# Two-layer decoder forward pass: retention, MLP, latent attention, MLP

A Trainium2 kernel in Tile, and a series of changes to it. Each change is traced through the code, then its result is given.

The kernel runs 256 tokens through a retention layer, an MLP, a latent-attention layer and a second MLP, unrolled in Python, with a residual kept in `x_home` in DRAM. In the products with weights, each fp32 operand is split into a high and a low F32R part, and TensorE sums three products of the parts; `gemm_pair` multiplies 2x2 blocks, using seven products instead of eight for the blocks that `kinds` marks, whose operand sums `with_sums` has formed. `sync` loads weight chunks into `raw`, ScalarE and VectorE split them into `wh` and `wl`, and VectorE, ScalarE and `gpsimd` handle norms, rotations and residual adds. A Python queue with a clock decides where in the code each follow-up step is issued: `later(n, fn)` places it n chunks on, and `tick`, `need` or a direct `run_first` runs it. Tile derives the semaphores from the reads and writes of each tile, and every tag has a fixed number of slots, such as 14 for `f2k`, 24 for `act` and 2 for `tp`.

## The inputs

The reference program's inputs, by name, type and shape:

~~~text
x: float32 [1, 256, 2048]
positions: int32 [1, 256]
norm_mix: float32 [2, 2048]
norm_mlp: float32 [2, 2048]
ret_w_in: float32 [1, 2048, 12288]
ret_w_out: float32 [1, 4096, 2048]
kv_norm_in: float32 [2048]
mla_w_kv_down: float32 [2048, 576]
mla_kv_norm: float32 [512]
mla_w_kv_up: float32 [512, 4096]
mla_k_nope_norm: float32 [128]
mla_k_pe_norm: float32 [64]
mla_w_dq: float32 [1, 2048, 1536]
mla_q_norm: float32 [1, 1536]
mla_w_uq: float32 [1, 1536, 3072]
mla_q_nope_norm: float32 [1, 128]
mla_q_pe_norm: float32 [1, 64]
mla_w_o: float32 [1, 2048, 2048]
mlp_w1: float32 [2, 2048, 8192]
mlp_w2: float32 [2, 8192, 2048]
~~~

## The kernel

This version passes the check below. Parts that the changes do not touch are left out, as marked.

~~~python
import itertools
import math
from contextlib import ExitStack
import numpy as np
import concourse.bass as bass
import concourse.tile as tile
from concourse import mybir
from concourse._compat import with_exitstack
F32 = mybir.dt.float32
F32R = mybir.dt.float32r
BF16 = mybir.dt.bfloat16
I32 = mybir.dt.int32
AF = mybir.ActivationFunctionType
ALU = mybir.AluOpType
AX = mybir.AxisListType
PSUM = bass.MemoryType.PSUM
class Firsts:
    def __init__(self, pairs):
        self.pairs = pairs
    def __len__(self):
        return len(self.pairs)
    def __getitem__(self, i):
        return self.pairs[i][0]
P = 128
NT = 2
S = NT * P
D = 2048
KD = D // P
NB = 4
EPS = 1e-6
RH, RDK, RDV = 8, 256, 512
NOPE, ROPE, MV, KVR, QR = 128, 64, 128, 512, 1536
KV_NBS, Q_NB = (320, 256), 384
GROUPS = (4, 4, 4, 4)
SEVEN = (3, 5, 7)
QUERY, FOUR = (3, 4, 6, 7), (3, 5, 6, 7)
PI = math.pi
G_MIX0, G_MLP0, G_KV, G_MIX1, G_MLP1 = 0, 16, 32, 48, 64
G_CKV, G_CQ, G_KN, G_QN, G_ALL = 80, 84, 96, 97, 98
C_INVR, C_INVM, C_MASK, C_ID, C_ALL = 0, 128, 160, 544, 672
MAGIC = 1.5 * 2.0**23
MAGIC_HI = 1.5 * 2.0**35
def _pi_parts():
    two_pi = 2 * PI
    c1 = round(two_pi * 2**9) / 2**9
    c2 = round((two_pi - c1) * 2**23) / 2**23
    return c1, c2, two_pi - c1 - c2
@with_exitstack
def yoco(ctx: ExitStack, tc: tile.TileContext, a):
    nc = tc.nc
    pool = ctx.enter_context(tc.tile_pool(name="sb", bufs=1))
    psum = ctx.enter_context(tc.tile_pool(name="ps", bufs=1, space=PSUM))
    def f2k(shape, name, dtype=F32):
        return pool.tile([P, *shape], dtype, tag="f2k", bufs=14, name=name)
    def small(w, name):
        return pool.tile([P, w], F32, tag="small", bufs=36, name=name)
    def shaped(t, shape):
        v = t[:, : math.prod(shape)]
        return v.rearrange("p (a b) -> p a b", a=shape[0]) if len(shape) == 2 else v
    def bank(tag, shape, name):
        t = psum.tile([P, 512], F32, tag=tag, bufs=4 if tag == "acc" else 2, name=name)
        return shaped(t, shape)
    def two_banks(name):
        return psum.tile([P, 2, 512], F32, tag="at", bufs=1, name=name)
    def act_tile(name, dtype=F32R):
        return pool.tile([P, 2, 2, S], dtype, tag="act", bufs=24, name=name)
    queue = []
    clock, count = [0], itertools.count()
    def later(n, fn):
        queue.append((clock[0] + n, next(count), fn))
    def run_first():
        i = min(range(len(queue)), key=lambda i: queue[i][:2])
        due, _, fn = queue.pop(i)
        fn()
    def tick():
        clock[0] += 1
        while queue and min(q[0] for q in queue) <= clock[0]:
            run_first()
    def need(items, n):
        while len(items) < n:
            run_first()
    gains = pool.tile([P, G_ALL], F32, name="gains")
    cst = pool.tile([P, C_ALL], F32, name="cst")
    pos_i = pool.tile([P, NT], I32, name="pos_i")
    gpe = pool.tile([P, 2 * ROPE], F32, name="gpe")
# ... lines 86 to 88 left out
    neg_half = pool.tile([P, 16], F32, name="neg_half")
# ... lines 90 to 92 left out
    dram = ctx.enter_context(tc.tile_pool(name="dr", bufs=1, space=bass.MemoryType.DRAM))
    x_home = [[dram.tile([P, 512], F32, name=f"xh_{t}_{b}") for b in range(NB)] for t in range(NT)]
    x = [[None] * NB for t in range(NT)]
    def x_tiles(name):
        def bring(b):
            both = act_tile(f"x_{name}{b}", F32)
            for t in range(NT):
                x[t][b] = both[:, t].rearrange("p i s -> p (i s)")
                nc.gpsimd.dma_start(x[t][b], x_home[t][b])
        for b in range(NB):
            later(2 * b, lambda b=b: bring(b))
    def to_home(c, p):
        for j in range(2):
            for t in range(NT):
                for part in c[t][j]:
                    nc.gpsimd.dma_start(x_home[t][2 * p + j], part, accum_op=ALU.add)
    def into_x(done, c, p):
        for j in range(2):
            later(2 * j, lambda j=j: done(2 * p + j, [c[t][j] for t in range(NT)]))
    def gain(col):
        return gains[:, col : col + 1]
    def rstd(total, n, w, name):
        m = small(w, f"{name}_m")
        nc.gpsimd.tensor_scalar(m, total, 1.0 / n, EPS, op0=ALU.mult, op1=ALU.add)
        r = small(w, f"{name}_r")
        nc.gpsimd.tensor_tensor(r, m, neg_half[:, :w], op=ALU.pow)
        return r
    def rstds(total, sizes, name):
        w = total.free_size()
        m, r = small(w, f"{name}_m"), small(w, f"{name}_r")
        view = m.rearrange("p (t i h) -> p t i h", t=NT, i=len(sizes))
        for i, n in enumerate(sizes):
            nc.vector.tensor_scalar(view[:, :, i], total[:, :, i], 1.0 / n, EPS, op0=ALU.mult, op1=ALU.add)
        nc.gpsimd.tensor_tensor(r, m, neg_half[:, :w], op=ALU.pow)
        return r.rearrange("p (t i h) -> p t i h", t=NT, i=len(sizes))
    def square_sum(src, acc, name):
        junk = pool.tile([P, 512], BF16, tag="junk", bufs=1, name=f"{name}_sq")
        nc.scalar.activation(junk[:, : src.free_size()], src, AF.Square, accum_out=acc)
    def split(h, l, src, scale=None):
        if scale is None:
            nc.scalar.copy(h, src)
            return nc.vector.tensor_tensor(l, src, h.bitcast(F32), op=ALU.subtract)
        nc.scalar.activation(h, src, AF.Copy, scale=scale)
        return nc.vector.scalar_tensor_tensor(
            l, src, scale, h.bitcast(F32), op0=ALU.mult, op1=ALU.subtract
        )
    def split_act(v, src, scales=(None, None)):
        if scales == (None, None):
            split(v[:, :, 0], v[:, :, 1], src)
        else:
            for j in range(2):
                split(v[:, j, 0], v[:, j, 1], src[:, j], scales[j])
    def transposed(srcs, name):
        tp = bank("tp", [2, S], name)
        for j in range(2):
            for t in range(NT):
                nc.tensor.transpose(tp[:, j, t * P : (t + 1) * P], srcs(t, j), ident)
        return tp
    def stream(w, chunk, cols, name, use, done=None, before=None):
        raw = pool.tile([P, 2048], F32, tag="raw", bufs=3, name=f"{name}_raw")
        if before is None:
            nc.sync.dma_start(raw[:, :cols], w[chunk])
        n = cols // 2
        for half in range(2):
            wh = pool.tile([P, 1024], F32R, tag="wh", bufs=5, name=f"{name}_wh{half}")
            wl = pool.tile([P, 1024], F32R, tag="wl", bufs=5, name=f"{name}_wl{half}")
            cuts = 1
            if before is not None:
                cuts = 1 if half else 2
                m = n // cuts
                for i in range(cuts):
                    lo = half * n + i * m
                    nc.sync.dma_start(raw[:, lo : lo + m], w[chunk][:, lo : lo + m])
                    if i == 0:
                        before(half)
            m = n // cuts
            for i in range(cuts):
                lo = half * n + i * m
                split(wh[:, i * m : (i + 1) * m], wl[:, i * m : (i + 1) * m], raw[:, lo : lo + m])
            use(half, wh, wl)
        if done is not None:
            queue.append((clock[0] + 1, -1, done))
        tick()
    def piece(w, chunk, acc, act, g, nk, nb, name, before=None, done=None):
        if before is None:
            need(act, 2 * g + 2)
        def use(half, wh, wl):
            for j in range(2):
                k = g * 4 + half * 2 + j
                rh, rl = (v[:, j * nb : (j + 1) * nb] for v in (wh, wl))
                for t in range(NT):
                    ah, al = (act[k // 2][:, j, i, t * P : (t + 1) * P] for i in range(2))
                    nc.tensor.matmul(acc[t], ah, rh, start=k == 0, stop=False)
                    nc.tensor.matmul(acc[t], ah, rl, start=False, stop=False)
                    nc.tensor.matmul(acc[t], al, rh, start=False, stop=k == nk - 1)
        stream(
            w, chunk, 4 * nb, f"{name}{g}", use, done and (lambda: done(acc)),
            before and (lambda half: before(2 * g + half)),
        )
    def gemm_t(w, chunk0, act, nk, name, done):
        acc = accs(512, name)
        n = nk // 8
        for g in range(n):
            need(act, 4 * g + 4)
            def use(half, wh, wl):
                for j in range(4):
                    k = g * 8 + half * 4 + j
                    a = act[k // 2][:, k % 2]
                    for f in range(2):
                        cols = slice(j * 256 + f * P, j * 256 + (f + 1) * P)
                        def low():
                            nc.tensor.matmul(acc[f][:, 0:S], wl[:, cols], a[:, 0], start=False, stop=False)
                        if k > 0:
                            low()
                        nc.tensor.matmul(
                            acc[f], wh[:, cols], a.rearrange("p i s -> p (i s)"), start=k == 0, stop=k == nk - 1
                        )
                        if k == 0:
                            low()
            stream(w, chunk0 + g, 2048, f"{name}{g}", use, (lambda: done(acc)) if g == n - 1 else None)
    def queued_behind(ins, before):
        tc.add_manual_dep(
            ins.ins, before.ins.name,
            mybir.DependencyInfo(mybir.DependencyClass.NoSync, mybir.DependencyReason.DATA), reason="order",
        )
    def quad(w, chunk, x, mm, name):
        raw = pool.tile([P, 2048], F32, tag="raw", bufs=3, name=f"{name}_raw")
        nc.sync.dma_start(raw, w[chunk])
        v, more = x
        def a(t, k):
            return [v[:, k, i, t * P : (t + 1) * P] for i in range(2)]
        def s(n):
            return [more[:, n // 2, i, n % 2 * P : (n % 2 + 1) * P] for i in range(2)]
        def parts(src, n, part, after=None):
            wh = pool.tile([P, 1024], F32R, tag="wh", bufs=5, name=f"{name}_wh{part}")
            wl = pool.tile([P, 1024], F32R, tag="wl", bufs=5, name=f"{name}_wl{part}")
            low = split(wh[:, : n * 512], wl[:, : n * 512], src)
            if after is not None:
                queued_behind(low, after)
            return [[i[:, j * 512 : (j + 1) * 512] for i in (wh, wl)] for j in range(n)]
        if more is None:
            b11, b22 = parts(raw[:, 0:1024], 2, 0)
            mm("c11", a(0, 0), b11)
            mm("c21", a(1, 0), b11)
            mm("c12", a(0, 1), b22)
            mm("c22", a(1, 1), b22)
            b12, b21 = parts(raw[:, 1024:], 2, 1)
            mm("c12", a(0, 0), b12)
            mm("c22", a(1, 0), b12)
            mm("c11", a(0, 1), b21)
            mm("c21", a(1, 1), b21)
            return
        u = [pool.tile([P, 2, 512], F32, tag="us", bufs=2, name=f"{name}_u{i}") for i in range(2)]
        nc.vector.tensor_tensor(
            u[0], raw[:, 0:1024].rearrange("p (i n) -> p i n", i=2),
            raw[:, 1024:1536].unsqueeze(1).to_broadcast([P, 2, 512]), op=ALU.add,
        )
        nc.vector.tensor_tensor(u[1][:, 0], u[0][:, 0], raw[:, 512:1024], op=ALU.add)
        summed_up = nc.vector.tensor_tensor(u[1][:, 1], u[1][:, 0], raw[:, 1536:], op=ALU.add)
        b11, b22 = parts(raw[:, 0:1024], 2, 0, summed_up)
        mm("p1", a(0, 0), b11)
        mm("c12", s(3), b22)
        (b21,) = parts(raw[:, 1536:], 1, 1, summed_up)
        mm("c11", a(0, 1), b21)
        u2, u4 = parts(u[1].rearrange("p i n -> p (i n)"), 2, 2)
        mm("c21", a(1, 1), u4)
        mm("p6", s(2), u2)
        u1, u3 = parts(u[0].rearrange("p i n -> p (i n)"), 2, 3)
        mm("p5", s(1), u1)
        mm("p7", s(0), u3)
    def gemm_pair(w, chunk0, act, kinds, name, done):
        made = {}
        total, count = {}, {}
        for seven in kinds:
            for key in ("c11", "c12", "c21"):
                total[key] = total.get(key, 0) + (1 if seven else 2)
            for key in ("p1", "p5", "p6", "p7") if seven else ("c22", "c22"):
                total[key] = total.get(key, 0) + 1
        def get(key):
            if key not in made:
                if key in ("p6", "p7"):
                    both = two_banks(f"{name}_p67")
                    made["p6"], made["p7"] = both[:, 0], both[:, 1]
                else:
                    made[key] = bank("tp" if key[0] == "p" else "acc", [512], f"{name}_{key}")
            return made[key]
        def mm(key, lhs, rhs):
            dst, n = get(key), count.get(key, 0)
            count[key] = n + 1
            (ah, al), (bh, bl) = lhs, rhs
            nc.tensor.matmul(dst, ah, bh, start=n == 0, stop=False)
            nc.tensor.matmul(dst, ah, bl, start=False, stop=False)
            nc.tensor.matmul(dst, al, bh, start=False, stop=n == total[key] - 1)
        for i in range(len(kinds)):
            need(act, i + 1)
            v, more = act[i]
            quad(w, chunk0 + i, (v, more if kinds[i] else None), mm, f"{name}{i}")
            if i == len(kinds) - 1:
                queue.append((clock[0] + 1, -1, lambda: pair_out(made, name, done)))
            tick()
    def pair_out(c, name, done):
# ... lines 294 to 300 left out
        def rest():
            nc.vector.tensor_tensor(v, o["p5"], v, op=ALU.subtract)
            nc.vector.tensor_tensor(o["p5"], o["p5"], u, op=ALU.subtract)
            done([[(o["c11"], o["p1"]), (o["c12"], v)], [(o["c21"], u), (o["c22"], o["p5"])]])
        later(1, rest)
    def summed(c):
        for row in c:
            for block in row:
                nc.vector.tensor_tensor(block[0], block[0], block[1], op=ALU.add)
        return [[block[0] for block in row] for row in c]
    def with_sums(blocks, name):
        blocks = blocks.rearrange("p j (t n) -> p (j t) n", t=NT)
        sums = f2k([4, P], f"{name}_sum")
        nc.vector.tensor_tensor(sums[:, 0:2], blocks[:, 0:2], blocks[:, 1:4:2], op=ALU.subtract)
        nc.vector.tensor_tensor(sums[:, 2], sums[:, 1], blocks[:, 0], op=ALU.subtract)
        nc.vector.tensor_tensor(sums[:, 3], blocks[:, 2], sums[:, 2], op=ALU.add)
        more = act_tile(f"{name}_more")
        split_act(more, sums.rearrange("p (j t) n -> p j (t n)", j=2))
        return more
    def accs(nb, name):
        return [bank("acc", [nb], f"{name}_acc{t}") for t in range(NT)]
    def gemm(w, chunk0, act, nk, nb, name, done, before=None):
        acc = accs(nb, name)
        n = nk // 4
        for g in range(n - 1):
            piece(w, chunk0 + g, acc, act, g, nk, nb, name, before)
        last_piece(w, chunk0, acc, act, nk, nb, name, done, before)
    def last_piece(w, chunk0, acc, act, nk, nb, name, done, before=None):
        g = nk // 4 - 1
        piece(w, chunk0 + g, acc, act, g, nk, nb, name, before, done)
    def gemm_blocks(w, chunk_of, w_pair, act, nk, name, done):
        n = nk // 4
        parts = Firsts(act)
        first = [accs(512, f"{name}{b}") for b in range(2)]
        for b in range(2):
            for g in range(n - 1):
                need(act, 2 * g + 2)
                piece(w, chunk_of(b) + g, first[b], parts, g, nk, 512, f"{name}{b}")
        for b in range(2):
            need(act, 2 * n)
            last_piece(w, chunk_of(b), first[b], parts, nk, 512, f"{name}{b}", lambda acc, b=b: done(b, acc))
        gemm_pair(w_pair, 0, act, [k in FOUR for k in range(8)], f"{name}p", lambda c: into_x(done, c, 1))
    def x_block_t(blocks, b, g0s, outs, name, sums):
        for k2 in range(2):
            tp = transposed(
                lambda t, j: blocks[t][:, (2 * k2 + j) * P : (2 * k2 + j + 1) * P], f"{name}_tp{b}{k2}"
            )
            for g0, out in zip(g0s, outs):
# ... lines 349 to 359 left out
                else:
                    split_act(v, tp, scales)
                    out.append((v, None))
    def x_rstd(ss, name):
        r = []
        for t in range(NT):
            tot = small(1, f"{name}_tot{t}")
            nc.vector.reduce_sum(tot, ss[t], axis=AX.X)
            r.append(rstd(tot, D, 1, f"{name}{t}"))
        return r
    def add_to_x(acc, b, ss, name):
        for t in range(NT):
            for part in acc[t] if isinstance(acc[t], tuple) else (acc[t],):
                nc.vector.tensor_tensor(x[t][b], part, x[t][b], op=ALU.add)
            if ss is not None:
                square_sum(x[t][b], ss[t][:, b : b + 1], f"{name}_{t}{b}")
    def into_next(ss, g0s, outs, r, name, sums=()):
        def done(b, acc):
            add_to_x(acc, b, ss, name)
            blocks = [x[t][b] for t in range(NT)]
            for t in range(NT):
                nc.gpsimd.dma_start(x_home[t][b], blocks[t])
            later(1, lambda: x_block_t(blocks, b, g0s, outs, name, sums))
            if b == NB - 1:
                r.extend(x_rstd(ss, name))
        return done
    c1, c2, c3 = _pi_parts()
    pos_f = pool.tile([P, NT], F32, name="pos_f")
    def sincos(inv, w, name):
        n = NT * w
        def f2k(shape, name):
            return shaped(act_tile(name, F32).rearrange("p j i s -> p (j i s)"), shape)
# ... lines 392 to 405 left out
        part = f2k([2, n], f"{name}_part")
        def less(dst, src, kk, c):
            nc.gpsimd.tensor_scalar(part, kk, c, None, op0=ALU.mult)
            nc.gpsimd.tensor_tensor(dst, src, part, op=ALU.subtract)
# ... lines 410 to 419 left out
        def finish(zero):
            sc = f2k([2, n], f"{name}_sc")
            nc.scalar.activation(sc, r, AF.Sin, bias=zero)
            return sc.rearrange("p i (t w) -> p i t w", t=NT)
        return finish
    scale = (NOPE + ROPE) ** -0.5
    rope_tab = pool.tile([P, 2, S], F32, name="rope_tab")
    pe_tabs = [[pool.tile([P, 2, ROPE], F32, name=f"petab{t}{i}") for i in range(2)] for t in range(NT)]
    gqn = pool.tile([P, 1], F32, name="gqn")
    def mla_tables():
        sm = mla_sc[0](no_turn[0])
        for t in range(NT):
            for i, s in ((0, 1.0), (1, scale)):
                tab = pe_tabs[t][i]
                g = gpe[:, i * ROPE : (i + 1) * ROPE]
                for half in range(2):
                    cols = slice(half * 32, half * 32 + 32)
                    other = slice(32 - half * 32, 64 - half * 32)
                    nc.vector.scalar_tensor_tensor(
                        tab[:, 0, cols], sm[:, 1, t], s, g[:, cols], op0=ALU.mult, op1=ALU.mult
                    )
                    nc.vector.scalar_tensor_tensor(
                        tab[:, 1, cols], sm[:, 0, t], s * (2 * half - 1), g[:, other], op0=ALU.mult, op1=ALU.mult
                    )
    def ret_tables():
        nc.vector.tensor_copy(pos_f, pos_i)
        ret_sc.append(sincos(cst[:, C_INVR : C_INVR + 128], 128, "tr"))
    def scale_tables():
        r0.extend(x_rstd(ss0, "n0"))
        zero = small(1, "no_turn")
        nc.gpsimd.tensor_scalar(zero, r0[1], 0.0, None, op0=ALU.mult)
        no_turn.append(zero)
        sc = ret_sc[0](zero)
        scaled = f2k([2, NT, P], "tr_scaled")
        for t in range(NT):
            nc.vector.tensor_scalar(scaled[:, :, t], sc[:, :, t], r0[t], None, op0=ALU.mult)
        def turn():
            nc.scalar.copy(rope_tab, transposed(lambda t, j: scaled[:, j, t], "tr_tp"))
        later(2, turn)
    act0, sums0, r0, ret_sc, mla_sc, no_turn = [], [], [], [], [], []
    def first_inputs(c):
        t = f2k([2, S], f"x0t_{c}")
        nc.sync.dma_start(t, a["xt"][:, 2 * c : 2 * c + 2, :])
        v = act_tile(f"a0_{c}")
        split_act(v, t, [gain(G_MIX0 + 2 * c + j) for j in range(2)])
        act0.append(v)
        sums0.append(None)
        if c in FOUR:
            def sum_up():
                again = f2k([2, S], f"x0s_{c}")
                nc.sync.dma_start(again, a["xt"][:, 2 * c : 2 * c + 2, :])
                for j in range(2):
                    nc.scalar.activation(again[:, j], again[:, j], AF.Copy, scale=gain(G_MIX0 + 2 * c + j))
                sums0[c] = with_sums(again, f"a0s_{c}")
            later(9 + c, sum_up)
    ss0 = [small(NB, f"ss0_{t}") for t in range(NT)]
    def x_in(t, b):
        return a["x"][t * P : (t + 1) * P, b * 512 : (b + 1) * 512]
    def load_x(b):
        for t in range(NT):
            x0 = f2k([512], f"x0_{t}{b}")
            nc.sync.dma_start(x0, x_in(t, b))
            square_sum(x0, ss0[t][:, b : b + 1], f"n0_{t}{b}")
            nc.gpsimd.dma_start(x_home[t][b], x0)
    def start(half):
        first_inputs(half)
        if half == 3:
            nc.sync.dma_start(pos_i, a["pos"])
            nc.sync.dma_start(cst, a["cst"])
            nc.sync.dma_start(gpe, a["gpe"])
        if half == 5:
            ret_tables()
        if half == 7:
            for b in range(NB):
                later(2 + b, lambda b=b: load_x(b))
            later(6, scale_tables)
            later(12, lambda: mla_sc.append(sincos(cst[:, C_INVM : C_INVM + 32], 32, "tm")))
            later(20, mla_tables)
    def ret_rope(acc, out, name, wait):
        u = f2k([2, S], f"{name}_u")
        for i in range(2):
            nc.scalar.copy(u[:, i], acc[i][:, S:])
            nc.vector.tensor_tensor(u[:, i], acc[i][:, 0:S], u[:, i], op=ALU.add)
        def rotate():
            q = f2k([2, S], f"{name}_q")
            v = f2k([2, S], f"{name}_v")
            cos = rope_tab[:, 1].unsqueeze(1).to_broadcast([P, 2, S])
            nc.vector.tensor_tensor(q, u, cos, op=ALU.mult)
            for i in range(2):
                nc.vector.tensor_tensor(v[:, i], u[:, 1 - i], rope_tab[:, 0], op=ALU.mult)
            nc.vector.tensor_tensor(q[:, 0], q[:, 0], v[:, 0], op=ALU.subtract)
            nc.vector.tensor_tensor(q[:, 1], q[:, 1], v[:, 1], op=ALU.add)
            out.append(q)
        later(wait, rotate)
    def ret_scores(h, qk, out):
        dec = f2k([S], f"dec{h}")
        nc.sync.dma_start(dec, a["decay"][h])
        def go():
# ... lines 518 to 523 left out
            st = f2k([3 * P], f"st{h}")
            nc.vector.tensor_tensor(st[:, 0:S], sc[:, 0:S], dec, op=ALU.mult)
            nc.vector.tensor_tensor(st[:, S:], sc[:, S:], dec[:, 0:P], op=ALU.mult)
            sh = f2k([3 * P], f"sh{h}", F32R)
            sl = f2k([3 * P], f"sl{h}", F32R)
            split(sh, sl, st)
            out.extend((sh, sl))
        return go
    def ret_out(h, s, v, gate, y_act):
# ... lines 533 to 542 left out
        for t in range(NT):
            so = small(1, f"so{h}{t}")
            square_sum(o[:, t], so, f"o{h}{t}")
            ro = rstd(so, RDV, 1, f"o{h}{t}")
            y = f2k([512], f"y{h}{t}")
            nc.vector.scalar_tensor_tensor(y, o[:, t], ro, gate[t], op0=ALU.mult, op1=ALU.mult)
            ys.append(y)
        def turn():
            for k2 in range(2):
                tp = transposed(lambda t, j: ys[t][:, (2 * k2 + j) * P : (2 * k2 + j + 1) * P], f"ytp{h}{k2}")
                yt = act_tile(f"y{h}{k2}")
                more = None
                if len(y_act) in (SEVEN if h < RH // 2 else SEVEN[1:]):
                    u = f2k([2, S], f"yu{h}{k2}")
                    nc.scalar.copy(u, tp)
                    split_act(yt, u)
                    more = with_sums(u, f"y{h}{k2}")
                else:
                    split_act(yt, tp)
                y_act.append((yt, more))
        later(2, turn)
    ss = [small(NB, f"ss1_{t}") for t in range(NT)]
    act, r = [], []
    into_n1 = into_next(ss, [G_MLP0], [act], r, "n1", SEVEN)
    halves = [[], []]
    def ret_projected(h, qk, gate, v, s):
        wait = 0 if h else 8
        def keyed(acc):
            ret_rope(acc, qk, f"rk{h}", max(wait - 4, 0))
            later(max(wait - 4, 0) + (2 if h else 1), ret_scores(h, qk, s))
        gemm_t(a["ret_w_qk"], h * 2, act0, KD, f"rq{h}", lambda acc: ret_rope(acc, qk, f"rq{h}", max(wait - 2, 0)))
        gemm_t(a["ret_w_qk"], (RH + h) * 2, act0, KD, f"rk{h}", keyed)
    def ret_valued(src, h, s, v, gate):
        for t in range(NT):
            vh = f2k([512], f"vh{h}{t}", F32R)
            vl = f2k([512], f"vl{h}{t}", F32R)
            split(vh, vl, src[t], r0[t])
            v.append((vh, vl))
        later(1, lambda: ret_out(h, s, v, gate, halves[h // 4]))
    def ret_out_half(i):
        w = a["ret_w_out"]
        if i:
            x_tiles("ro")
        for p in range(2):
            first = SEVEN[1:] if i else SEVEN
            def done(c, p=p):
                into_x(into_n1, c, p) if i else to_home(c, p)
            gemm_pair(w, p * 16 + 8 * i, halves[i], [k in first for k in range(8)], f"ro{i}{p}", done)
    for h in range(RH):
        qk, gate, v, s = [], [], [], []
        if h == 0:
            def gated(acc, gate=gate):
                src = [f2k([512], f"gate_raw{t}") for t in range(NT)]
                for t in range(NT):
                    nc.scalar.copy(src[t], acc[t])
                def silu():
                    for t in range(NT):
                        g = f2k([512], f"gate0{t}")
                        nc.scalar.activation(g, src[t], AF.Silu, scale=r0[t])
                        gate.append(g)
                later(8, silu)
            gemm(a["ret_w_gv0"], 0, act0, KD, 512, "rg0", gated, start)
            ret_projected(h, qk, gate, v, s)
            gemm(
                a["ret_w_gv0"], 4, act0, KD, 512, "rv0",
                lambda acc, v=v, s=s, gate=gate: ret_valued(acc, 0, s, v, gate),
            )
            continue
        def paired(c, h=h, gate=gate, v=v, s=s):
            c = summed(c)
            for t in range(NT):
                nc.scalar.activation(c[t][0], c[t][0], AF.Silu, scale=r0[t])
                gate.append(c[t][0])
            ret_valued([c[t][1] for t in range(NT)], h, s, v, gate)
        ret_projected(h, qk, gate, v, s)
        if h == RH // 2:
            ret_out_half(0)
        need(r0, NT)
        while None in [sums0[k] for k in FOUR]:
            run_first()
        gemm_pair(a["ret_w_gv"], (h - 1) * 8, list(zip(act0, sums0)), [k in FOUR for k in range(8)], f"rp{h}", paired)
    ret_out_half(1)
    def mlp(layer, act, r, done):
        w1, w2 = a[f"mlp_w1_{layer}"], a[f"mlp_w2_{layer}"]
        f0 = 0
        for gi, nf in enumerate(GROUPS):
            hid, blocks = [], []
            kinds = [i in FOUR for i in range(2 * nf)]
            last = gi == len(GROUPS) - 1
            def up(c, p, hid=hid, blocks=blocks):
                need(r, NT)
                c = summed(c)
                for t in range(NT):
                    for i in range(2):
                        nc.scalar.activation(c[t][i], c[t][i], AF.Relu, scale=r[t])
                def turn(i):
                    for q in (2 * i, 2 * i + 1):
                        name = f"hid{layer}_{p}{q}"
                        tp = transposed(
                            lambda t, j: c[t][q // 2][:, (q % 2 * 2 + j) * P : (q % 2 * 2 + j + 1) * P], f"{name}_tp"
                        )
                        u = f2k([2, S], f"{name}_u")
                        nc.scalar.activation(u, tp, AF.Square)
                        v = act_tile(name)
                        split_act(v, u)
                        blocks.append((v, with_sums(u, name) if len(blocks) in FOUR else None))
                        hid.append(v)
                later(0, lambda: turn(0))
                later(1, lambda: turn(1))
            for p in range(f0 // 2, (f0 + nf) // 2):
                seven = SEVEN if p else SEVEN[1:]
                gemm_pair(
                    w1, p * 8, act, [i in seven for i in range(8)], f"u{layer}_{p}", lambda c, p=p, up=up: up(c, p)
                )
            if last:
                x_tiles(f"mlp{layer}")
            for p in range(2):
                if last and p:
                    for b in (2, 3):
                        need(hid, 2 * nf)
                        gemm(
                            a[f"mlp_w2t_{layer}"], (b - 2) * nf, hid, 4 * nf, 512, f"d{layer}_{gi}{b}",
                            lambda acc, b=b: done(b, acc),
                        )
                    continue
                def add(c, p=p, last=last):
                    into_x(done, c, p) if last else to_home(c, p)
                gemm_pair(w2, p * 32 + 2 * f0, blocks, kinds, f"d{layer}_{gi}{p}", add)
            f0 += nf
    ss = [small(NB, f"ss2_{t}") for t in range(NT)]
    act_kv, act_q, r2 = [], [], []
    mlp(0, act, r, into_next(ss, [G_KV, G_MIX1], [act_kv, act_q], r2, "n2", QUERY))
    need(r2, 2)
    def pe_rope(dst, u, src, t, i, heads):
        def tab(j, lo, n):
            return pe_tabs[t][i][:, j, lo : lo + n].unsqueeze(1).to_broadcast([P, heads, n])
        nc.vector.tensor_tensor(dst, src, tab(0, 0, 64), op=ALU.mult)
        nc.vector.tensor_tensor(u[:, :, 0:32], src[:, :, 32:64], tab(1, 0, 32), op=ALU.mult)
        nc.vector.tensor_tensor(u[:, :, 32:64], src[:, :, 0:32], tab(1, 32, 32), op=ALU.mult)
        nc.vector.tensor_tensor(dst, dst, u, op=ALU.add)
    down = [[], []]
    sck = [small(2, f"sck{t}") for t in range(NT)]
    rc, ckv = [], []
    kpe_t = pool.tile([P, 2, S], F32R, name="kpe_t")
    def downed(acc, b):
        for t in range(NT):
            d = f2k([KV_NBS[b]], f"down{t}{b}")
            nc.scalar.activation(d, acc[t], AF.Copy, scale=r2[t])
            down[t].append(d)
            square_sum(d[:, 0:S], sck[t][:, b : b + 1], f"ck{t}{b}")
# ... lines 693 to 712 left out
        def turn():
            tp = transposed(lambda t, j: kps[t][:, j].rearrange("p h c -> p (h c)"), "kpe_tp")
            nc.scalar.copy(kpe_t, tp)
            for k2 in range(2):
                tp = transposed(lambda t, j: down[t][k2][:, j * P : (j + 1) * P], f"ckvtp{k2}")
                v = act_tile(f"ckv{k2}")
                split_act(v, tp, [gain(G_CKV + 2 * k2 + j) for j in range(2)])
                ckv.append(v)
# ... lines 721 to 736 left out
        def turn():
            for k2 in range(2):
                tp = transposed(lambda t, j: cqb[t][:, (2 * k2 + j) * P : (2 * k2 + j + 1) * P], f"cqtp{b}{k2}")
                v = act_tile(f"cq{b}{k2}")
                split_act(v, tp, [gain(G_CQ + b * 4 + 2 * k2 + j) for j in range(2)])
                cq.append(v)
        later(1, turn)
    def queried_pair(c):
        c = summed(c)
        for j in range(2):
            queried([c[t][j] for t in range(NT)], j)
# ... lines 748 to 771 left out
        def turn():
            tp = transposed(lambda t, j: kr[t][:, 1, j], f"kntp{b}")
            kt = act_tile(f"kt{b}")
            split(kt[:, 0], kt[:, 1], tp, gain(G_KN))
            k_t.append(kt)
# ... lines 777 to 809 left out
        def turn():
            tp = transposed(lambda t, j: qr[t][0][:, j, 0:NOPE], f"qntp{b}")
            raw = f2k([2, S], f"qt{b}")
            nc.scalar.activation(raw, tp, AF.Copy, scale=gqn)
            qt = [f2k([2, S], f"qt{b}{i}", F32R) for i in range(2)]
            split(qt[0], qt[1], raw)
            tp = transposed(lambda t, j: qr[t][1][:, j].rearrange("p i c -> p (i c)"), f"qptp{b}")
            qpe = f2k([2, S], f"qpe{b}", F32R)
            nc.scalar.copy(qpe, tp)
            later(3, lambda: score(b, qt, qpe))
        later(3, turn)
    def score(b, qt, qpe):
# ... lines 822 to 855 left out
        def turn():
            pt = []
            for hh in range(2):
                tp = bank("tp", [3 * P], f"ptp{b}{hh}")
                for i, src in enumerate((p[0][:, hh], p[1][:, hh, 0:P], p[1][:, hh, P:])):
                    nc.tensor.transpose(tp[:, i * P : (i + 1) * P], src, ident)
                o = f2k([3 * P], f"pt{b}{hh}")
                nc.scalar.copy(o, tp)
                pt.append(o)
            later(2, lambda: values(b, pt))
        later(3, turn)
    def values(b, pt):
        o = bank("tp", [2, S], f"ao{b}")
# ... lines 869 to 871 left out
        v = act_tile(f"ot{b}")
        if b in FOUR:
            u = f2k([2, S], f"ou{b}")
            nc.scalar.copy(u, o)
            split_act(v, u)
            o_act.append((v, with_sums(u, f"ot{b}")))
        else:
            split_act(v, o)
            o_act.append((v, None))
    for b in range(8):
        gemm(a["mla_w_uq"], b * 3, cq, 12, Q_NB, f"uq{b}", lambda acc, b=b: query(acc, b))
    ss = [small(NB, f"ss3_{t}") for t in range(NT)]
    act, r = [], []
    x_tiles("wo")
    gemm_blocks(
        a["mla_w_o"], lambda b: b * 4, a["mla_w_op"], o_act, KD, "wo", into_next(ss, [G_MLP1], [act], r, "n3", SEVEN)
    )
    def finish(b, acc):
        add_to_x(acc, b, None, "")
        for t in range(NT):
            nc.sync.dma_start(a["out"][t * P : (t + 1) * P, b * 512 : (b + 1) * 512], x[t][b])
    mlp(1, act, r, finish)
    while queue:
        run_first()
def _chunks(w, nb, kb=4):
    k, n = w.shape
    w = w.reshape(k // (kb * P), kb, P, n // nb, nb).transpose(3, 0, 2, 1, 4)
    return np.ascontiguousarray(w).reshape(-1, P, kb * nb)
def _quads(w):
    k, n = w.shape
    w = w.reshape(k // 256, 2, P, n // 1024, 2, 512).transpose(3, 0, 2, 1, 4, 5)
    w = np.stack([w[:, :, :, 0, 0], w[:, :, :, 1, 1], w[:, :, :, 0, 1], w[:, :, :, 1, 0]], axis=3)
    return np.ascontiguousarray(w).reshape(-1, P, 2048)
# ... lines 905 to 921 left out
def kernel(**inputs):
# ... lines 923 to 926 left out
    def cols(v):
        return v.reshape(-1, P).T
# ... lines 929 to 937 left out
    gv = np.stack(
        [w_in[:, -RH * RDV :].reshape(D, RH, RDV), w_in[:, 2 * RH * RDK : -RH * RDV].reshape(D, RH, RDV)], axis=2
    )
    arrays = {
        "x": x,
        "xt": x.T.reshape(KD, P, S).transpose(1, 0, 2),
        "pos": g["positions"].reshape(NT, P).T,
        "gains": gains,
        "gpe": np.broadcast_to(gpe, (P, 2 * ROPE)),
        "cst": cst,
        "decay": dec,
        "ret_w_qk": _chunks(w_in[:, : 2 * RH * RDK], RDK, 8),
        "ret_w_gv0": _chunks(gv[:, 0].reshape(D, 2 * RDV), RDV),
        "ret_w_gv": _quads(gv[:, 1:].reshape(D, (RH - 1) * 2 * RDV)),
        "ret_w_out": _quads(g["ret_w_out"][0]),
        "mla_w_kv_up": _chunks(g["mla_w_kv_up"], 512),
        "mla_w_dq": _chunks(g["mla_w_dq"][0], 512),
        "mla_w_dqp": _quads(g["mla_w_dq"][0][:, :1024]),
        "mla_w_uq": _chunks(g["mla_w_uq"][0], Q_NB),
        "mla_w_o": _chunks(g["mla_w_o"][0][:, :1024], 512),
        "mla_w_op": _quads(g["mla_w_o"][0][:, 1024:]),
    }
    down = g["mla_w_kv_down"]
    arrays["mla_w_kv_down_0"] = _chunks(np.concatenate([down[:, :256], down[:, 512:]], axis=1), KV_NBS[0])
    arrays["mla_w_kv_down_1"] = _chunks(down[:, 256:512], KV_NBS[1])
    for i in range(2):
        arrays[f"mlp_w1_{i}"] = _quads(g["mlp_w1"][i])
        arrays[f"mlp_w2_{i}"] = _quads(g["mlp_w2"][i])
        arrays[f"mlp_w2t_{i}"] = _chunks(g["mlp_w2"][i][-512 * GROUPS[-1] :, 1024:], 512)
    arrays = {n: np.ascontiguousarray(v) for n, v in arrays.items()}
    nc = bacc.Bacc("TRN2", target_bir_lowering=False, num_devices=1)
    aps = {
        n: nc.dram_tensor(f"in_{n}", v.shape, mybir.dt.from_np(v.dtype), kind="ExternalInput").ap()
        for n, v in arrays.items()
    }
    aps["out"] = nc.dram_tensor("out_0", (S, D), F32, kind="ExternalOutput").ap()
    with tile.TileContext(nc) as tc:
        yoco(tc, aps)
    r = run_bass_kernel_spmd(nc, [{f"in_{n}": v for n, v in arrays.items()}], core_ids=[0])
    return r.results[0]["out_0"].reshape(1, S, D)
~~~

## The check

Each version is built for the chip and then run in the instruction-level simulator with its race detector on. The run must end, and the outputs must be finite and agree with the reference within bounds. A version can fail by a data race (a PSUM bank conflict among them), a semaphore race, a deadlock, NaN or inf, wrong values, a read of memory that it has not written, or a refusal by the build. The simulator fills memory that was never written with NaN and refuses most reads of bytes that still belong to an earlier tile. Tile gives a tile its slot at its first write; tiles of one tag take their slots in the order in which the code first writes them, while other ready work may be reordered; a deadlock over slots is found when the kernel is built.

## Change 1, to the kernel above

~~~diff
--- before.py
+++ after.py
@@ -466,11 +466,9 @@
         sums0.append(None)
         if c in FOUR:
             def sum_up():
-                again = f2k([2, S], f"x0s_{c}")
-                nc.sync.dma_start(again, a["xt"][:, 2 * c : 2 * c + 2, :])
                 for j in range(2):
-                    nc.scalar.activation(again[:, j], again[:, j], AF.Copy, scale=gain(G_MIX0 + 2 * c + j))
-                sums0[c] = with_sums(again, f"a0s_{c}")
+                    nc.scalar.activation(t[:, j], t[:, j], AF.Copy, scale=gain(G_MIX0 + 2 * c + j))
+                sums0[c] = with_sums(t, f"a0s_{c}")
             later(9 + c, sum_up)
     ss0 = [small(NB, f"ss0_{t}") for t in range(NT)]
     def x_in(t, b):
~~~

The change makes sum_up scale the tile t that first_inputs already loaded, in place of a second load of the same columns into a new tile again. Two things are to be checked: whether the 14 slots of tag f2k can serve every first write in code order while four t tiles stay live until sum_up, and whether both split_act reads of t precede its in-place scaling.

`first_inputs` runs for c = 3, 5, 6, 7 at clock 1, 2, 3, 3, so `later(9 + c, sum_up)` falls due at 13, 16, 18 and 19, and each `t` keeps its `f2k` slot until then. The tick to 12, behind the last chunk of `rv0`, is earlier. It issues `ret_valued` (two `vh`, two `vl`), then `silu` (two gates), then `rotate` for `rq0`. Held by then: four `x0t`, `rq0_u`, `rk0_u`, `dec0`, four value tiles, two gates, which is 13. `rq0_q` is the 14th, and `rq0_v` finds no slot.

No holder can leave. `rq0_u` and `rq0_q` still take part in operations with `v`, and `rk0_u` waits for the next `rotate`. `dec0` is read by the write of `st` and the gates by that of `y`, both later `f2k` tiles; the value tiles serve `ret_out`, whose scores `sh` and `sl` are later `f2k` tiles too. Each `x0t` waits for `with_sums`, whose `sums = f2k(...)` also stands behind `rq0_v`. The circle is closed.

The four reads in `split_act` precede the in-place scaling in code, and Tile tracks that write after read; this place holds.

Verdict: it deadlocks.

Result: the version deadlocked.

~~~text
DeadlockException: Deadlock detected!
Tile rq0_v_740 (needed by I-742, InstTensorTensor from kernel.py::507) is waiting for a slot of tag 'f2k' of pool 'sb' (bufs=14); all of that tag's slots are held by dec0_552, gate00_735, gate01_737, rk0_u_547, rq0_q_739, rq0_u_436, vh00_727, vh01_731, vl00_728, vl01_732, x0t_3_176, x0t_5_231, x0t_6_288, x0t_7_315.
Tile rp1_c11_1092 (needed by I-1093, InstMatmult from kernel.py::283) is waiting for a slot of tag 'acc' of pool 'ps' (bufs=4); all of that tag's slots are held by rk1_acc0_900, rk1_acc1_901, rq1_acc0_753, rq1_acc1_754.
Tile rp12_wh1_1176 (needed by I-1178, InstTensorCopy from kernel.py::133) is waiting for a slot of tag 'wh' of pool 'sb' (bufs=5); all of that tag's slots are held by rp10_wh0_1088, rp10_wh1_1108, rp11_wh0_1126, rp11_wh1_1142, rp12_wh0_1160.
[cut]
~~~

## Change 2, to the kernel above

~~~diff
--- before.py
+++ after.py
@@ -131,11 +131,12 @@
     def split(h, l, src, scale=None):
         if scale is None:
             nc.scalar.copy(h, src)
-            return nc.vector.tensor_tensor(l, src, h.bitcast(F32), op=ALU.subtract)
-        nc.scalar.activation(h, src, AF.Copy, scale=scale)
-        return nc.vector.scalar_tensor_tensor(
-            l, src, scale, h.bitcast(F32), op0=ALU.mult, op1=ALU.subtract
-        )
+            nc.vector.tensor_tensor(l, src, h.bitcast(F32), op=ALU.subtract)
+        else:
+            nc.scalar.activation(h, src, AF.Copy, scale=scale)
+            nc.vector.scalar_tensor_tensor(
+                l, src, scale, h.bitcast(F32), op0=ALU.mult, op1=ALU.subtract
+            )
     def split_act(v, src, scales=(None, None)):
         if scales == (None, None):
             split(v[:, :, 0], v[:, :, 1], src)
@@ -210,11 +211,6 @@
                         if k == 0:
                             low()
             stream(w, chunk0 + g, 2048, f"{name}{g}", use, (lambda: done(acc)) if g == n - 1 else None)
-    def queued_behind(ins, before):
-        tc.add_manual_dep(
-            ins.ins, before.ins.name,
-            mybir.DependencyInfo(mybir.DependencyClass.NoSync, mybir.DependencyReason.DATA), reason="order",
-        )
     def quad(w, chunk, x, mm, name):
         raw = pool.tile([P, 2048], F32, tag="raw", bufs=3, name=f"{name}_raw")
         nc.sync.dma_start(raw, w[chunk])
@@ -223,12 +219,10 @@
             return [v[:, k, i, t * P : (t + 1) * P] for i in range(2)]
         def s(n):
             return [more[:, n // 2, i, n % 2 * P : (n % 2 + 1) * P] for i in range(2)]
-        def parts(src, n, part, after=None):
+        def parts(src, n, part):
             wh = pool.tile([P, 1024], F32R, tag="wh", bufs=5, name=f"{name}_wh{part}")
             wl = pool.tile([P, 1024], F32R, tag="wl", bufs=5, name=f"{name}_wl{part}")
-            low = split(wh[:, : n * 512], wl[:, : n * 512], src)
-            if after is not None:
-                queued_behind(low, after)
+            split(wh[:, : n * 512], wl[:, : n * 512], src)
             return [[i[:, j * 512 : (j + 1) * 512] for i in (wh, wl)] for j in range(n)]
         if more is None:
             b11, b22 = parts(raw[:, 0:1024], 2, 0)
@@ -242,17 +236,17 @@
             mm("c11", a(0, 1), b21)
             mm("c21", a(1, 1), b21)
             return
+        b11, b22 = parts(raw[:, 0:1024], 2, 0)
         u = [pool.tile([P, 2, 512], F32, tag="us", bufs=2, name=f"{name}_u{i}") for i in range(2)]
         nc.vector.tensor_tensor(
             u[0], raw[:, 0:1024].rearrange("p (i n) -> p i n", i=2),
             raw[:, 1024:1536].unsqueeze(1).to_broadcast([P, 2, 512]), op=ALU.add,
         )
         nc.vector.tensor_tensor(u[1][:, 0], u[0][:, 0], raw[:, 512:1024], op=ALU.add)
-        summed_up = nc.vector.tensor_tensor(u[1][:, 1], u[1][:, 0], raw[:, 1536:], op=ALU.add)
-        b11, b22 = parts(raw[:, 0:1024], 2, 0, summed_up)
+        nc.vector.tensor_tensor(u[1][:, 1], u[1][:, 0], raw[:, 1536:], op=ALU.add)
         mm("p1", a(0, 0), b11)
         mm("c12", s(3), b22)
-        (b21,) = parts(raw[:, 1536:], 1, 1, summed_up)
+        (b21,) = parts(raw[:, 1536:], 1, 1)
         mm("c11", a(0, 1), b21)
         u2, u4 = parts(u[1].rearrange("p i n -> p (i n)"), 2, 2)
         mm("c21", a(1, 1), u4)
@@ -466,11 +460,9 @@
         sums0.append(None)
         if c in FOUR:
             def sum_up():
-                again = f2k([2, S], f"x0s_{c}")
-                nc.sync.dma_start(again, a["xt"][:, 2 * c : 2 * c + 2, :])
                 for j in range(2):
-                    nc.scalar.activation(again[:, j], again[:, j], AF.Copy, scale=gain(G_MIX0 + 2 * c + j))
-                sums0[c] = with_sums(again, f"a0s_{c}")
+                    nc.scalar.activation(t[:, j], t[:, j], AF.Copy, scale=gain(G_MIX0 + 2 * c + j))
+                sums0[c] = with_sums(t, f"a0s_{c}")
             later(9 + c, sum_up)
     ss0 = [small(NB, f"ss0_{t}") for t in range(NT)]
     def x_in(t, b):
@@ -609,11 +601,14 @@
             )
             continue
         def paired(c, h=h, gate=gate, v=v, s=s):
-            c = summed(c)
-            for t in range(NT):
-                nc.scalar.activation(c[t][0], c[t][0], AF.Silu, scale=r0[t])
-                gate.append(c[t][0])
-            ret_valued([c[t][1] for t in range(NT)], h, s, v, gate)
+            for t, j in ((0, 0), (1, 0), (0, 1), (1, 1)):
+                nc.gpsimd.dma_start(c[t][j][0], c[t][j][1], accum_op=ALU.add)
+            def landed():
+                for t in range(NT):
+                    nc.scalar.activation(c[t][0][0], c[t][0][0], AF.Silu, scale=r0[t])
+                    gate.append(c[t][0][0])
+                ret_valued([c[t][1][0] for t in range(NT)], h, s, v, gate)
+            later(1, landed)
         ret_projected(h, qk, gate, v, s)
         if h == RH // 2:
             ret_out_half(0)
@@ -627,7 +622,7 @@
         f0 = 0
         for gi, nf in enumerate(GROUPS):
             hid, blocks = [], []
-            kinds = [i in FOUR for i in range(2 * nf)]
+            kinds = [i in SEVEN for i in range(2 * nf)]
             last = gi == len(GROUPS) - 1
             def up(c, p, hid=hid, blocks=blocks):
                 need(r, NT)
@@ -645,7 +640,7 @@
                         nc.scalar.activation(u, tp, AF.Square)
                         v = act_tile(name)
                         split_act(v, u)
-                        blocks.append((v, with_sums(u, name) if len(blocks) in FOUR else None))
+                        blocks.append((v, with_sums(u, name) if len(blocks) in SEVEN else None))
                         hid.append(v)
                 later(0, lambda: turn(0))
                 later(1, lambda: turn(1))
~~~

The change drops queued_behind, splits b11 and b22 before the sums, reuses t in sum_up, adds block pairs by accumulating DMA in paired, and uses SEVEN for mlp's down projections. Two things are to be checked: whether f2k's 14 slots suffice with t and the pair tiles held longer, and whether landed reads each c[t][j][0] only after its accumulation is complete.

`paired` is first reached for h = 1, since the branch `if h == 0:` ends in `continue`; no pair tile exists while head 0 is issued. The reused `t` does: c = 3, 5, 6, 7 are loaded at clock 1, 2, 3, 3 and are due in `sum_up` at 13, 16, 18, 19. At tick 12 `ret_valued`, `silu` and the `rotate` of `rq0` are issued. `f2k` then holds four `x0t`, `rq0_u`, `rk0_u`, `dec0`, two `vh`, two `vl` and two gates, 13 of 14. `rq0_q` fills the last slot and `rq0_v` waits.

Its slot can only come from work behind it. `rq0_u` and `rq0_q` need the operations on `v`; `rk0_u` needs the following `rotate`; `dec0`, the gates and the values need `go` and `ret_out`, due at 13, which first write `st`, `sh`, `sl` and `y` in the same tag; every `x0t` needs `with_sums`, which first writes its `sums` tile there. Nothing moves: a deadlock at build.

`landed` reads `c[t][j][0]` after a tracked DMA write, so Tile makes it wait for that DMA's full completion. This place is sound.

Verdict: it deadlocks.

Result: the version deadlocked.

~~~text
DeadlockException: Deadlock detected!
Tile rq0_v_740 (needed by I-742, InstTensorTensor from kernel.py::501) is waiting for a slot of tag 'f2k' of pool 'sb' (bufs=14); all of that tag's slots are held by dec0_552, gate00_735, gate01_737, rk0_u_547, rq0_q_739, rq0_u_436, vh00_727, vh01_731, vl00_728, vl01_732, x0t_3_176, x0t_5_231, x0t_6_288, x0t_7_315.
Tile rp1_c11_1092 (needed by I-1093, InstMatmult from kernel.py::277) is waiting for a slot of tag 'acc' of pool 'ps' (bufs=4); all of that tag's slots are held by rk1_acc0_900, rk1_acc1_901, rq1_acc0_753, rq1_acc1_754.
Tile rp12_wh1_1176 (needed by I-1178, InstTensorCopy from kernel.py::133) is waiting for a slot of tag 'wh' of pool 'sb' (bufs=5); all of that tag's slots are held by rp10_wh0_1088, rp10_wh1_1108, rp11_wh0_1126, rp11_wh1_1142, rp12_wh0_1160.
[cut]
~~~

## Change 3, to the kernel above

This one passes the check and is taken as given; later changes start from it.

~~~diff
--- before.py
+++ after.py
@@ -464,13 +464,11 @@
         split_act(v, t, [gain(G_MIX0 + 2 * c + j) for j in range(2)])
         act0.append(v)
         sums0.append(None)
-        if c in FOUR:
+        if c in SEVEN:
             def sum_up():
-                again = f2k([2, S], f"x0s_{c}")
-                nc.sync.dma_start(again, a["xt"][:, 2 * c : 2 * c + 2, :])
                 for j in range(2):
-                    nc.scalar.activation(again[:, j], again[:, j], AF.Copy, scale=gain(G_MIX0 + 2 * c + j))
-                sums0[c] = with_sums(again, f"a0s_{c}")
+                    nc.scalar.activation(t[:, j], t[:, j], AF.Copy, scale=gain(G_MIX0 + 2 * c + j))
+                sums0[c] = with_sums(t, f"a0s_{c}")
             later(9 + c, sum_up)
     ss0 = [small(NB, f"ss0_{t}") for t in range(NT)]
     def x_in(t, b):
@@ -618,9 +616,9 @@
         if h == RH // 2:
             ret_out_half(0)
         need(r0, NT)
-        while None in [sums0[k] for k in FOUR]:
+        while None in [sums0[k] for k in SEVEN]:
             run_first()
-        gemm_pair(a["ret_w_gv"], (h - 1) * 8, list(zip(act0, sums0)), [k in FOUR for k in range(8)], f"rp{h}", paired)
+        gemm_pair(a["ret_w_gv"], (h - 1) * 8, list(zip(act0, sums0)), [k in SEVEN for k in range(8)], f"rp{h}", paired)
     ret_out_half(1)
     def mlp(layer, act, r, done):
         w1, w2 = a[f"mlp_w1_{layer}"], a[f"mlp_w2_{layer}"]
~~~

## Change 4, on top of change 3

~~~diff
--- before.py
+++ after.py
@@ -131,11 +131,12 @@
     def split(h, l, src, scale=None):
         if scale is None:
             nc.scalar.copy(h, src)
-            return nc.vector.tensor_tensor(l, src, h.bitcast(F32), op=ALU.subtract)
-        nc.scalar.activation(h, src, AF.Copy, scale=scale)
-        return nc.vector.scalar_tensor_tensor(
-            l, src, scale, h.bitcast(F32), op0=ALU.mult, op1=ALU.subtract
-        )
+            nc.vector.tensor_tensor(l, src, h.bitcast(F32), op=ALU.subtract)
+        else:
+            nc.scalar.activation(h, src, AF.Copy, scale=scale)
+            nc.vector.scalar_tensor_tensor(
+                l, src, scale, h.bitcast(F32), op0=ALU.mult, op1=ALU.subtract
+            )
     def split_act(v, src, scales=(None, None)):
         if scales == (None, None):
             split(v[:, :, 0], v[:, :, 1], src)
@@ -210,11 +211,6 @@
                         if k == 0:
                             low()
             stream(w, chunk0 + g, 2048, f"{name}{g}", use, (lambda: done(acc)) if g == n - 1 else None)
-    def queued_behind(ins, before):
-        tc.add_manual_dep(
-            ins.ins, before.ins.name,
-            mybir.DependencyInfo(mybir.DependencyClass.NoSync, mybir.DependencyReason.DATA), reason="order",
-        )
     def quad(w, chunk, x, mm, name):
         raw = pool.tile([P, 2048], F32, tag="raw", bufs=3, name=f"{name}_raw")
         nc.sync.dma_start(raw, w[chunk])
@@ -223,12 +219,10 @@
             return [v[:, k, i, t * P : (t + 1) * P] for i in range(2)]
         def s(n):
             return [more[:, n // 2, i, n % 2 * P : (n % 2 + 1) * P] for i in range(2)]
-        def parts(src, n, part, after=None):
+        def parts(src, n, part):
             wh = pool.tile([P, 1024], F32R, tag="wh", bufs=5, name=f"{name}_wh{part}")
             wl = pool.tile([P, 1024], F32R, tag="wl", bufs=5, name=f"{name}_wl{part}")
-            low = split(wh[:, : n * 512], wl[:, : n * 512], src)
-            if after is not None:
-                queued_behind(low, after)
+            split(wh[:, : n * 512], wl[:, : n * 512], src)
             return [[i[:, j * 512 : (j + 1) * 512] for i in (wh, wl)] for j in range(n)]
         if more is None:
             b11, b22 = parts(raw[:, 0:1024], 2, 0)
@@ -242,17 +236,17 @@
             mm("c11", a(0, 1), b21)
             mm("c21", a(1, 1), b21)
             return
+        b11, b22 = parts(raw[:, 0:1024], 2, 0)
         u = [pool.tile([P, 2, 512], F32, tag="us", bufs=2, name=f"{name}_u{i}") for i in range(2)]
         nc.vector.tensor_tensor(
             u[0], raw[:, 0:1024].rearrange("p (i n) -> p i n", i=2),
             raw[:, 1024:1536].unsqueeze(1).to_broadcast([P, 2, 512]), op=ALU.add,
         )
         nc.vector.tensor_tensor(u[1][:, 0], u[0][:, 0], raw[:, 512:1024], op=ALU.add)
-        summed_up = nc.vector.tensor_tensor(u[1][:, 1], u[1][:, 0], raw[:, 1536:], op=ALU.add)
-        b11, b22 = parts(raw[:, 0:1024], 2, 0, summed_up)
+        nc.vector.tensor_tensor(u[1][:, 1], u[1][:, 0], raw[:, 1536:], op=ALU.add)
         mm("p1", a(0, 0), b11)
         mm("c12", s(3), b22)
-        (b21,) = parts(raw[:, 1536:], 1, 1, summed_up)
+        (b21,) = parts(raw[:, 1536:], 1, 1)
         mm("c11", a(0, 1), b21)
         u2, u4 = parts(u[1].rearrange("p i n -> p (i n)"), 2, 2)
         mm("c21", a(1, 1), u4)
@@ -625,7 +619,7 @@
         f0 = 0
         for gi, nf in enumerate(GROUPS):
             hid, blocks = [], []
-            kinds = [i in FOUR for i in range(2 * nf)]
+            kinds = [i in SEVEN for i in range(2 * nf)]
             last = gi == len(GROUPS) - 1
             def up(c, p, hid=hid, blocks=blocks):
                 need(r, NT)
@@ -643,7 +637,7 @@
                         nc.scalar.activation(u, tp, AF.Square)
                         v = act_tile(name)
                         split_act(v, u)
-                        blocks.append((v, with_sums(u, name) if len(blocks) in FOUR else None))
+                        blocks.append((v, with_sums(u, name) if len(blocks) in SEVEN else None))
                         hid.append(v)
                 later(0, lambda: turn(0))
                 later(1, lambda: turn(1))
~~~

The change removes queued_behind, issues the split of b11 and b22 before the sums in u, and uses SEVEN instead of FOUR for mlp's down projections. Two things are to be checked: whether the slots of raw, wh, wl and us are always freed without the manual order, and whether kinds and the more tiles in blocks agree at every index.

`queued_behind` added a NoSync edge between two VectorE instructions; it carried no data. In a seven-product quad the code now writes `wh` and `wl` part 0, then `u[0]` and `u[1]`, then parts 1, 2 and 3. Part 0 is spent by `p1` and `c12` before part 1 is written, part 1 by `c11` before part 2, part 2 by `c21` and `p6` before part 3. At each first write every older tile of `wh` and `wl` has its last matmul earlier in code, against 5 slots. The two `us` tiles are read by parts 2 and 3 of their own quad, and `raw` by nothing outside its quad, against 2 and 3 slots. A slot is thus freed by earlier code only, so no circle can form; the split and the sums merely read `raw`, so their exchange alters no value.

In `mlp`, `kinds` tests `i in SEVEN` and `blocks.append` tests `len(blocks) in SEVEN`, so indices 3, 5 and 7 have both. Block 6 becomes plain; `total` counts it from the same `kinds`, giving `c22` ten products over five plain quads. The first seven-product quad stays 3.

Verdict: it passes the check.

Result: the version passed the check.
